# Rescheduling of the side work (scores, retention, top-k rounds, final-norm lead) around the output-projection window

A Trainium2 kernel in raw Bass, reviewed for correctness before it was run.

## The reference

~~~python
import math
import jax, jax.numpy as jnp
from jax import lax
import numpy as np
D_MODEL = 1024
BATCH = 1
SEQ = 1024
DEPTH = 2
S5_WIDTH = 256
S5_GROUP = 16
S5_GROUPS = S5_WIDTH // S5_GROUP
S5_STATE = 64
S5_DT_MIN = 0.001
S5_DT_MAX = 0.1
DSA_HEADS = 8
DSA_HEAD_DIM = 64
DSA_WIDTH = DSA_HEADS * DSA_HEAD_DIM
DSA_KV_DIM = 64
IDX_HEADS = 4
IDX_DIM = 64
DSA_TOPK_MAX = 256
Q_BLOCK = 128
RET_HEADS = 4
RET_HEAD_DIM = 64
RET_WIDTH = RET_HEADS * RET_HEAD_DIM
RET_CHUNK = 128
ROPE_BASE = 10000.0
REL_BUCKETS = 32
REL_MAX_DIST = 128
D_FF = ((8 * D_MODEL // 3 + 255) // 256) * 256
MIX_WIDTH = S5_WIDTH + DSA_WIDTH + RET_WIDTH
IN_SPLITS = (S5_WIDTH,
             DSA_WIDTH, DSA_KV_DIM, DSA_KV_DIM,
             IDX_HEADS * IDX_DIM, IDX_DIM, IDX_HEADS,
             RET_WIDTH, RET_WIDTH, RET_WIDTH, RET_WIDTH)
IN_WIDTH = sum(IN_SPLITS)
RMS_EPS = 1e-6
GN_EPS = 1e-6
NEG_INF = -1e30
kernel_name = "hybrid_s5_dsa_retention_trunk"
def rmsnorm(x, g):
    xf = x.astype(jnp.float32)
    y = xf * lax.rsqrt(jnp.mean(xf * xf, axis=-1, keepdims=True) + RMS_EPS)
    return (y * g.astype(jnp.float32)).astype(x.dtype)
def t5_bucket(dist):
    n = jnp.maximum(dist, 0)
    max_exact = REL_BUCKETS // 2
    nf = jnp.maximum(n, 1).astype(jnp.float32)
    large = max_exact + (jnp.log(nf / max_exact) / math.log(REL_MAX_DIST / max_exact)
                         * (REL_BUCKETS - max_exact)).astype(jnp.int32)
    large = jnp.minimum(large, REL_BUCKETS - 1)
    return jnp.where(n < max_exact, n, large)
def rotary(x, pos):
    half = x.shape[-1] // 2
    inv = ROPE_BASE ** (-jnp.arange(half, dtype=jnp.float32) / half)
    ang = pos.astype(jnp.float32)[:, None] * inv[None, :]
    cos = jnp.cos(ang)[None, :, None, :]
    sin = jnp.sin(ang)[None, :, None, :]
    x1, x2 = x[..., :half], x[..., half:]
    return jnp.concatenate([x1 * cos - x2 * sin, x2 * cos + x1 * sin], axis=-1)
def s5_mixer(u, a_re, a_im, log_dt, b_re, b_im, c_re, c_im, d_skip, glu_w, glu_b):
    bsz, seq, _ = u.shape
    f32 = jnp.float32
    uf = u.astype(f32).reshape(bsz, seq, S5_GROUPS, S5_GROUP)
    ar, ai = a_re.astype(f32), a_im.astype(f32)
    dt = jnp.exp(log_dt.astype(f32))[:, None]
    mag = jnp.exp(ar * dt)
    ang = ai * dt
    abr, abi = mag * jnp.cos(ang), mag * jnp.sin(ang)
    den = ar * ar + ai * ai
    nr, ni = abr - 1.0, abi
    cr = (nr * ar + ni * ai) / den
    ci = (ni * ar - nr * ai) / den
    br, bi = b_re.astype(f32), b_im.astype(f32)
    bbr = cr[..., None] * br - ci[..., None] * bi
    bbi = cr[..., None] * bi + ci[..., None] * br
    xr = jnp.einsum('blgp,gnp->blgn', uf, bbr)
    xi = jnp.einsum('blgp,gnp->blgn', uf, bbi)
    a_r = jnp.broadcast_to(abr, (1, seq, S5_GROUPS, S5_STATE))
    a_i = jnp.broadcast_to(abi, (1, seq, S5_GROUPS, S5_STATE))
    def combine(e1, e2):
        a1r, a1i, b1r, b1i = e1
        a2r, a2i, b2r, b2i = e2
        return (a2r * a1r - a2i * a1i,
                a2r * a1i + a2i * a1r,
                a2r * b1r - a2i * b1i + b2r,
                a2r * b1i + a2i * b1r + b2i)
    _, _, hr, hi = lax.associative_scan(combine, (a_r, a_i, xr, xi), axis=1)
    y = (jnp.einsum('blgn,gpn->blgp', hr, c_re.astype(f32))
         - jnp.einsum('blgn,gpn->blgp', hi, c_im.astype(f32))
         + d_skip.astype(f32)[None, None] * uf)
    y = jax.nn.gelu(y.reshape(bsz, seq, S5_WIDTH))
    y = y * jax.nn.sigmoid(y @ glu_w.astype(f32) + glu_b.astype(f32))
    return y.astype(u.dtype)
def dsa_attention(q, k, v, q_idx, k_idx, w_idx, rel_bias):
    f32 = jnp.float32
    bsz, seq = q.shape[0], q.shape[1]
    k_sel = min(DSA_TOPK_MAX, seq // 4)
    n_blk = seq // Q_BLOCK
    def to_blocks(a):
        return jnp.swapaxes(a.reshape((bsz, n_blk, Q_BLOCK) + a.shape[2:]), 0, 1)
    kidx = k_idx.astype(f32)
    key_pos = jnp.arange(seq, dtype=jnp.int32)
    scale = DSA_HEAD_DIM ** -0.5
    def block(args):
        qb, qib, wb, start = args
        q_pos = start + jnp.arange(Q_BLOCK, dtype=jnp.int32)
        dots = jnp.einsum('bqhd,bsd->bqhs', qib.astype(f32), kidx) * (IDX_DIM ** -0.5)
        score = jnp.einsum('bqhs,bqh->bqs', jax.nn.relu(dots), wb.astype(f32)) * (IDX_HEADS ** -0.5)
        causal = key_pos[None, None, :] <= q_pos[None, :, None]
        score = jnp.where(causal, score, NEG_INF)
        _, sel = lax.top_k(score, k_sel)
        flat = sel.reshape(bsz, Q_BLOCK * k_sel, 1)
        kg = jnp.take_along_axis(k, flat, axis=1).reshape(bsz, Q_BLOCK, k_sel, DSA_KV_DIM)
        vg = jnp.take_along_axis(v, flat, axis=1).reshape(bsz, Q_BLOCK, k_sel, DSA_KV_DIM)
        dist = q_pos[None, :, None] - sel
        bias = jnp.moveaxis(rel_bias[t5_bucket(dist)], -1, 2)
        logits = (jnp.einsum('bqhd,bqkd->bqhk', qb, kg).astype(f32) * scale
                  + bias.astype(f32))
        logits = jnp.where((dist >= 0)[:, :, None, :], logits, NEG_INF)
        p = jax.nn.softmax(logits, axis=-1).astype(v.dtype)
        return jnp.einsum('bqhk,bqkd->bqhd', p, vg)
    starts = jnp.arange(n_blk, dtype=jnp.int32) * Q_BLOCK
    out = lax.map(block, (to_blocks(q), to_blocks(q_idx), to_blocks(w_idx), starts))
    return jnp.swapaxes(out, 0, 1).reshape(bsz, seq, DSA_WIDTH)
def retention(q, k, v, g, gn_w):
    f32 = jnp.float32
    bsz, seq, _ = q.shape
    nc = seq // RET_CHUNK
    pos = jnp.arange(seq, dtype=jnp.int32)
    shp = (bsz, seq, RET_HEADS, RET_HEAD_DIM)
    qf = rotary(q.astype(f32).reshape(shp), pos)
    kf = rotary(k.astype(f32).reshape(shp), pos) * (RET_HEAD_DIM ** -0.5)
    vf = v.astype(f32).reshape(shp)
    cshp = (bsz, nc, RET_CHUNK, RET_HEADS, RET_HEAD_DIM)
    qc, kc, vc = qf.reshape(cshp), kf.reshape(cshp), vf.reshape(cshp)
    gamma = 1.0 - 2.0 ** (-5.0 - jnp.arange(RET_HEADS, dtype=f32))
    log_g = jnp.log(gamma)
    i = jnp.arange(RET_CHUNK, dtype=f32)
    diff = i[:, None] - i[None, :]
    decay = jnp.where(diff >= 0, jnp.exp(log_g[:, None, None] * jnp.maximum(diff, 0.0)), 0.0)
    qk = jnp.einsum('bnihd,bnjhd->bnhij', qc, kc) * decay[None, None]
    inner = jnp.einsum('bnhij,bnjhd->bnihd', qk, vc)
    wk = jnp.exp(log_g[:, None] * (RET_CHUNK - 1.0 - i)[None, :])
    kv = jnp.einsum('bnjhd,hj,bnjhe->bnhde', kc, wk, vc)
    g_chunk = jnp.exp(log_g * RET_CHUNK)[None, :, None, None]
    def step(state, kv_n):
        return g_chunk * state + kv_n, state
    init = jnp.zeros((bsz, RET_HEADS, RET_HEAD_DIM, RET_HEAD_DIM), f32)
    _, prev = lax.scan(step, init, jnp.swapaxes(kv, 0, 1))
    prev = jnp.swapaxes(prev, 0, 1)
    wq = jnp.exp(log_g[:, None] * (i + 1.0)[None, :])
    cross = jnp.einsum('bnihd,bnhde->bnihe', qc, prev) * wq.T[None, None, :, :, None]
    o = (inner + cross).reshape(shp)
    mu = jnp.mean(o, axis=-1, keepdims=True)
    var = jnp.mean(jnp.square(o - mu), axis=-1, keepdims=True)
    o = ((o - mu) * lax.rsqrt(var + GN_EPS)).reshape(bsz, seq, RET_WIDTH) * gn_w.astype(f32)
    return (jax.nn.silu(g.astype(f32)) * o).astype(q.dtype)
def setup_inputs(seed: int = 0) -> dict:
    key = jax.random.key(seed)
    ks = jax.random.split(key, 24)
    f32 = jnp.float32
    nrm = lambda k, s: jax.random.normal(k, s, f32)
    G, N, P = S5_GROUPS, S5_STATE, S5_GROUP
    lo, hi = math.log(S5_DT_MIN), math.log(S5_DT_MAX)
    return {
        "x": nrm(ks[0], (BATCH, SEQ, D_MODEL)),
        "w_in": nrm(ks[1], (DEPTH, D_MODEL, IN_WIDTH)) * D_MODEL ** -0.5,
        "w_out": nrm(ks[2], (DEPTH, MIX_WIDTH, D_MODEL)) * MIX_WIDTH ** -0.5,
        "norm_mix": 1.0 + 0.02 * nrm(ks[3], (DEPTH, D_MODEL)),
        "ssm_a_re": -0.5 + 0.01 * nrm(ks[4], (DEPTH, G, N)),
        "ssm_a_im": math.pi * jnp.arange(N, dtype=f32)[None, None, :] + 0.01 * nrm(ks[5], (DEPTH, G, N)),
        "ssm_log_dt": lo + (hi - lo) * jax.random.uniform(ks[6], (DEPTH, G), f32),
        "ssm_b_re": nrm(ks[7], (DEPTH, G, N, P)) * (2.0 * P) ** -0.5,
        "ssm_b_im": nrm(ks[8], (DEPTH, G, N, P)) * (2.0 * P) ** -0.5,
        "ssm_c_re": nrm(ks[9], (DEPTH, G, P, N)) * (2.0 * N) ** -0.5,
        "ssm_c_im": nrm(ks[10], (DEPTH, G, P, N)) * (2.0 * N) ** -0.5,
        "ssm_d": nrm(ks[11], (DEPTH, G, P)),
        "ssm_glu_w": nrm(ks[12], (DEPTH, S5_WIDTH, S5_WIDTH)) * S5_WIDTH ** -0.5,
        "ssm_glu_b": 0.01 * nrm(ks[13], (DEPTH, S5_WIDTH)),
        "rel_bias": 0.5 * nrm(ks[14], (REL_BUCKETS, DSA_HEADS)),
        "ret_gn": 1.0 + 0.02 * nrm(ks[15], (DEPTH, RET_WIDTH)),
        "norm_ffn": 1.0 + 0.02 * nrm(ks[16], (DEPTH, D_MODEL)),
        "w_ffn_in": nrm(ks[17], (DEPTH, D_MODEL, 2 * D_FF)) * D_MODEL ** -0.5,
        "w_ffn_out": nrm(ks[18], (DEPTH, D_FF, D_MODEL)) * D_FF ** -0.5,
        "norm_final": 1.0 + 0.02 * nrm(ks[19], (D_MODEL,)),
    }
def reference(x, w_in, w_out, norm_mix, ssm_a_re, ssm_a_im, ssm_log_dt, ssm_b_re, ssm_b_im,
              ssm_c_re, ssm_c_im, ssm_d, ssm_glu_w, ssm_glu_b, rel_bias, ret_gn,
              norm_ffn, w_ffn_in, w_ffn_out, norm_final):
    bsz, seq, _ = x.shape
    split_pts = [int(s) for s in np.cumsum(IN_SPLITS)[:-1]]
    for l in range(DEPTH):
        h = rmsnorm(x, norm_mix[l])
        proj = h @ w_in[l]
        (u, dq, dk, dv, iq, ik, iw, rq, rk, rv, rg) = jnp.split(proj, split_pts, axis=-1)
        y_a = s5_mixer(u, ssm_a_re[l], ssm_a_im[l], ssm_log_dt[l], ssm_b_re[l], ssm_b_im[l],
                       ssm_c_re[l], ssm_c_im[l], ssm_d[l], ssm_glu_w[l], ssm_glu_b[l])
        y_b = dsa_attention(dq.reshape(bsz, seq, DSA_HEADS, DSA_HEAD_DIM), dk, dv,
                            iq.reshape(bsz, seq, IDX_HEADS, IDX_DIM), ik, iw, rel_bias)
        y_c = retention(rq, rk, rv, rg, ret_gn[l])
        mix = jnp.concatenate([y_a, y_b.astype(x.dtype), y_c], axis=-1)
        x = x + mix @ w_out[l]
        h = rmsnorm(x, norm_ffn[l])
        gate, up = jnp.split(h @ w_ffn_in[l], 2, axis=-1)
        x = x + (jax.nn.silu(gate) * up) @ w_ffn_out[l]
    return rmsnorm(x, norm_final)
_drawn_inputs = setup_inputs
def setup_inputs(seed=0):
    import zlib
    import numpy as np
    out = dict(_drawn_inputs(seed))
    spreads = {}
    factors = {'ssm_a_re': 64.0,
     'ssm_a_im': 24.32,
     'ssm_log_dt': 200.0,
     'ssm_b_re': 32.616,
     'ssm_b_im': 33.512,
     'ssm_c_re': 32.768,
     'ssm_c_im': 33.16,
     'ssm_glu_b': 64.0,
     'ret_gn': 5.481,
     'norm_final': 22.936,
     'norm_ffn': 3.91}
    for name, (base, spread) in spreads.items():
        noise = np.random.default_rng([zlib.crc32(name.encode()), seed]).standard_normal(out[name].shape)
        drawn = base * np.exp(spread * noise) if base else spread * noise
        out[name] = __import__('jax').numpy.asarray(drawn.astype(out[name].dtype))
    for name, factor in factors.items():
        out[name] = (out[name] * factor).astype(out[name].dtype)
    return out
~~~

## The kernel before

This version passed the check below.

Parts that the change does not touch are left out, as marked.

~~~python
from contextlib import ExitStack
import numpy as np
import concourse.bass as bass
from concourse import mybir
ALU = mybir.AluOpType
ACTF = mybir.ActivationFunctionType
F32 = mybir.dt.float32
F32R = mybir.dt.float32r
AX_X = mybir.AxisListType.X
ds = bass.ds
P = 128
T, D, DEPTH = 1024, 1024, 2
HALF = 512
KT = D // P
TT = HALF // P
NB = T // P
D_FF = 2816
FF_CHUNKS = (4, 6, 6, 6)
TOPK = 256
HEADS, DH = 8, 64
PAIRS = HEADS // 2
IDX_HEADS = 4
RH = 4
BUCKETS = 32
EPS = 1e-6
NONCAUSAL = -1e38
TAKEN = -3e38
MASKED = -1e31
S5_STEPS = 8
NK = [P * (b + 1) for b in range(NB)]
BLOCK_ROUNDS = [max(0, min(n - TOPK, TOPK)) // 8 for n in NK]
C_Q, C_K, C_V, C_IQ, C_IK, C_IW, C_RET = 256, 768, 832, 896, 1152, 1216, 1220
U_VK, U_II, U_IQ, U_RET, U_Q, N_PROJ = 2, 3, 4, 6, 14, 18
N_OUT = 8
FFN = []
for _c, _n in enumerate(FF_CHUNKS):
    for _f in range(_n):
        if _c == 0 or _f:
            FFN.append(("gate", _c, _f))
        FFN.append(("up", _c, _f))
    if _c + 1 < len(FF_CHUNKS):
        FFN.append(("gate", _c + 1, 0))
    FFN += [("down", _c, _m) for _m in range(KT)]
LAST_CHUNK = len(FF_CHUNKS) - 1
FFN_AT = [sum(FF_CHUNKS[:c]) for c in range(len(FF_CHUNKS))]
UNITS = 4 * (N_PROJ + N_OUT + len(FFN))
GROUPS = {"A": (0, 1), "B": (1, 1), "C": (2, 2), "D": (4, 2), "E": (6, 1), "F": (7, 1),
          "C0": (2, 1), "C1": (3, 1), "D0": (4, 1), "D1": (5, 1)}
RET_BANKS = "ABEF"
def cost(step):
    if step[0] == "round":
        return 2.2 * (NK[step[1]] + 150) / 1000
    return {"dma": 1.0, "diag": 1.0, "s5_prep": 3.0, "scores": 7.0}.get(step[0], 5.0)
def weave(main, side, first=0, last=None):
    last = len(main) if last is None else last
    total = sum(cost(s) for s in side) or 1.0
    out, n, spent = [], 0, 0.0
    for i, unit in enumerate(main):
        out.append(unit)
        share = 0.0 if i < first else min(1.0, (i + 1 - first) / (last - first)) * total
        while n < len(side) and spent + cost(side[n]) / 2 <= share:
            spent += cost(side[n])
            out.append(side[n])
            n += 1
    return out + side[n:]
def blend(steps, others):
    out, n = [], 0
    for i, step in enumerate(steps):
        out.append(step)
        while n < len(others) and (n + 1) * len(steps) <= (i + 1) * len(others):
            out.append(others[n])
            n += 1
    return out + others[n:]
def rounds(b, first=0, last=None):
    return [("round", b, r) for r in range(first, BLOCK_ROUNDS[b] if last is None else last)]
def retention_steps(l, h, first=0, last=15):
    return [("retention", l, h, s) for s in range(first, last)]
def score_steps(l, h):
    blocks = range(max(2, TT * h), TT * (h + 1))
    n = 2 * len(blocks)
    return [("scores", l, h, s) for s in range(n + 1)]
def param_steps(l):
    return [("dma", "params", l, n) for n in range(10)] + [("dma", "s5_params", l, n) for n in range(8)]
def step_pairs(l, h):
    return 2 if (l, h) == (0, 0) else 1
def attend_steps(l, h, b):
    return [("attend", l, h, b, j, s) for j in range(0, PAIRS, step_pairs(l, h)) for s in range(2)]
def plan():
    counter = [0]
    def window(kind, l, h):
        n = {"proj": N_PROJ, "mixout": N_OUT, "ffn": len(FFN)}[kind]
        u = counter[0]
        counter[0] += n
        return [(kind, l, h, i, u + i) for i in range(n + 1)]
    def scales():
        return [("rstd", None), ("diag",), ("spread", "row")]
    out = [("boot", t) for t in range(TT + 1)]
    out += [("rstd", "boot"), ("diag",), ("spread", "fill"), ("fillnorm", "xs", 0, 0, "tmp")]
    main = window("proj", 0, 0)
    side = [("boot", t) for t in range(TT + 1, NB + 2)] + [("bias", s) for s in range(3)]
    out += weave(main[:4], blend(param_steps(0), side)) + main[4:5] + [("rstd", "boot"), ("diag",)]
    sc = score_steps(0, 0)
    out += main[5:6] + [("s5_set", 0, 0), ("s5_set", 0, 1)]
    for n in range(3):
        out += main[6 + n:7 + n] + [sc[n], ("s5_set", 0, 2 + n)]
    out += weave(main[9:15], rounds(2, 0, 4) + sc[3:4] + rounds(2, 4, 10) + sc[4:] + rounds(2, 10) + rounds(3, 0, 8))
    out += main[15:16] + [("spread", "fill")] + retention_steps(0, 0, 0, 2) + main[16:17]
    out += retention_steps(0, 0, 2, 3) + main[17:18]
    drain = main[18:]
    main = window("proj", 0, 1)
    out += [("fillnorm", "xa", 0, main[0][-1], "tmp")] + drain
    out += [("dma", "store_x1_first", main[0][-1]), ("dma", "load_bias", 0), ("dma", "store_x0", 0)]
    s5 = [("s5", 0, s) for s in range(16)]
    ret = blend(retention_steps(0, 0, 3), [("s5_prep", 0, n) for n in range(6)])
    out += weave(main[:14], blend(ret + s5, rounds(3, 8, 16)), 0)
    att = [attend_steps(0, 0, b) for b in range(TT)]
    side = blend(att[0] + att[1] + att[2], rounds(3, 16)) + att[3] + [("attend_end", 0, 0, s) for s in range(2)]
    out += weave(main[14:], side, 0, 6)
    out += [("dma", "load_x0", 0)]
    def late(l):
        sc = score_steps(l, 1)
        ret = retention_steps(l, 1)
        side = [sc[0], ret[0], sc[1], ret[1], sc[2]] + blend(sc[3:] + ret[2:], rounds(4))
        for b in range(TT, NB):
            side += blend(attend_steps(l, 1, b), rounds(b + 1) if b + 1 < NB else [])
        return side + [("attend_end", l, 1, s) for s in range(2)]
    def mix_and_ffn(l, h, side, lead=()):
        mix = window("mixout", l, h)
        ffn = window("ffn", l, h)
        n_mix = round(len(side) * 7 / (7 + len(ffn) - 10))
        got = mix[:1] + list(lead) + weave(mix[1:N_OUT], side[:n_mix], 0, N_OUT - 2)
        got += [("fillraw", DEPTH + l, 0)] + mix[N_OUT:] + [("fillraw", DEPTH + l, 1), ("sums", "inside")]
        got += ffn[:1] + scales() + weave(ffn[1:], side[n_mix:], 0, len(ffn) - 11)
        if (l, h) == (0, 0):
            for n, step in enumerate(param_steps(1)[:10]):
                got.insert(got.index(ffn[45 + 2 * n]), step)
        return got
    out += [("fillmix", 0, 0, counter[0])] + mix_and_ffn(0, 0, late(0))
    main = window("mixout", 0, 1)
    out += main[:1] + [("sums", None)]
    side = [("rstd", None), ("diag",), ("spread", "fill")] + [("dma", "load_xa", n) for n in range(4)] + param_steps(1)[10:14]
    out += weave(main[1:N_OUT], side)
    drain = main[N_OUT:]
    main = window("proj", 1, 0)
    out += [("fillnorm", "xa", 1, main[0][-1], "scratch")] + drain
    side = [("sums", None), ("rstd", None), ("diag",)] + param_steps(1)[14:]
    out += weave(main[:8], side + [("s5_set", 1, s) for s in range(5)])
    sc = score_steps(1, 0)
    out += weave(main[8:15], sc[:3] + blend(rounds(2, 0, 12), sc[3:])) + main[15:16] + [("spread", "fill")]
    out += weave(main[16:18], rounds(2, 12))
    ffn = window("ffn", 0, 1)
    out += [("fillnorm", "xs", DEPTH, ffn[0][-1], "tmp")] + main[18:]
    side = blend(retention_steps(1, 0), rounds(3, 0, 16)) + attend_steps(1, 0, 0)
    side += blend(attend_steps(1, 0, 1), rounds(3, 16))
    for b in range(2, TT):
        side += attend_steps(1, 0, b)
    side += [("attend_end", 1, 0, s) for s in range(2)]
    out += weave(ffn, side, 0, len(ffn) - 10)
    main = window("proj", 1, 1)
    out += [("sums", "inside")] + main[:1] + scales() + [("dma", "swap_x", main[0][-1])]
    out += weave(main[1:N_PROJ], [("s5_prep", 1, n) for n in range(6)] + [("s5", 1, s) for s in range(16)], 0, 15)
    out += [("fillmix", 1, 0, counter[0])] + main[N_PROJ:]
    out += mix_and_ffn(1, 0, late(1))
    side = [("final", 0, t) for t in range(TT + 2)]
    out += mix_and_ffn(1, 1, side, [("dma", "load_final", 0), ("sums", None), ("rstd", "final0")])
    out += [("sums", None), ("rstd", "final1")]
    out += [("final", 1, t) for t in range(TT + 2)]
    assert counter[0] == UNITS
    return out
PLAN = plan()
GEMMS = {"proj": N_PROJ, "mixout": N_OUT, "ffn": len(FFN)}
UNIT = [step[:4] for step in PLAN if step[0] in GEMMS and step[3] < GEMMS[step[0]]]
def unit_bank(kind, i):
    return "AB"[i % 2]
def unit_width(u):
    kind, _, _, i = UNIT[u]
    return P * FF_CHUNKS[FFN[i][1]] if kind == "ffn" and FFN[i][0] == "down" else 1024
def deferred(kind, l, h):
    return (kind, l, h) == ("proj", 1, 1) or kind == "ffn" and (l, h) != (0, 1)
def mix_order(l):
    return (2, 3, 4, 5, 6, 0, 1, 7) if l else (0, 1, 6, 7, 2, 3, 4, 5)
def unit_pieces(u):
    kind, _, _, i = UNIT[u]
    return 2 if kind == "proj" and i == U_VK else 1
LOADED = []
for _u in range(UNITS):
    LOADED.append((LOADED[_u - 3] if _u >= 3 else 0) + 16 * unit_pieces(_u))
def boot_blocks(t):
    first = t - (t > TT)
    last = TT * (1 + (t > TT))
    return first if first < last else None, first - 1 if first > last - TT else None
class Counts:
    def __init__(self):
        self.count = {}
    def add(self, sem, n=1):
        self.count[sem] = self.count.get(sem, 0) + n
        return self.count[sem]
    def now(self, sem):
        return self.count.get(sem, 0)
def constants():
    f = np.float32
    parts = {}
    parts["ident"] = np.eye(P, dtype=f)
    parts["ones"] = np.ones((P, P), f)
    parts["noncausal"] = np.triu(np.full((P, P), NONCAUSAL, f), 1)
    parts["quads"] = np.kron(np.eye(4, dtype=f), np.ones((32, 32), f))
    inv = (f(10000.0) ** (-np.arange(32, dtype=f) / f(32))).astype(f)
    ang = (np.arange(T, dtype=f)[:, None] * inv[None, :]).astype(f).astype(np.float64)
    for n, fn in (("cos", np.cos), ("sin", np.sin)):
        parts[n] = fn(ang).astype(f).reshape(NB, P, 32).transpose(1, 0, 2).reshape(P, NB * 32)
    gamma = 1.0 - 2.0 ** (-5.0 - np.arange(RH, dtype=np.float64))
    lg = np.log(gamma)
    i = np.arange(P, dtype=np.float64)
    diff = i[None, :] - i[:, None]
    dec = np.where(diff[None] >= 0, np.exp(lg[:, None, None] * np.maximum(diff, 0.0)[None]), 0.0)
    parts["decay"] = (dec * 0.125).astype(f).transpose(1, 0, 2).reshape(P, RH * P)
    parts["wk"] = (np.exp(lg[None, :] * (P - 1.0 - i)[:, None]) * 0.125).astype(f)
    wq = np.exp(lg[:, None] * (i + 1.0)[None, :])
    parts["wq"] = np.stack([np.repeat(wq[2 * t:2 * t + 2], 64, axis=0) for t in range(2)], 1).astype(f).reshape(P, 2 * P)
    gc = np.exp(lg * P)
    parts["gchunk"] = np.stack([np.repeat(gc[2 * t:2 * t + 2], 64) for t in range(2)], 1).astype(f)
    dist = np.maximum(255 - np.arange(384), 0)
    nf = np.maximum(dist, 1).astype(f)
    large = 16 + (np.log(nf / f(16)).astype(f) / f(np.log(8.0)) * f(16)).astype(np.int32)
    bucket = np.where(dist < 16, dist, np.minimum(large, BUCKETS - 1))
    hot = np.zeros((P, 384), f)
    hot[bucket, np.arange(384)] += 1.0
    hot[BUCKETS - 1, :] -= 1.0
    parts["buckets"] = hot[:, ::-1]
    at, n = {}, 0
    for k, a in parts.items():
        at[k] = (n, a.shape[1])
        n += a.shape[1]
    return np.ascontiguousarray(np.concatenate(list(parts.values()), 1)), at
def build_trunk(nc, x, w_in, w_out, norm_mix, a_re, a_im, log_dt, b_re, b_im, c_re, c_im, ssm_d, glu_w,
                glu_b, rel_bias, ret_gn, norm_ffn, w_ffn_in, w_ffn_out, norm_final, const, out, at):
    ctx = ExitStack()
    with ctx:
        def sb(name, shape, dt=F32, where=None):
            return (where or ctx).enter_context(nc.sbuf_tensor(name, shape, dt))
        n_const = at["buckets"][0]
        cst = sb("cst", [P, n_const])
        def table(name):
            o, n = at[name]
            return cst[:, o:o + n]
        ident, ones = table("ident"), table("ones")
        bias_win = sb("bias_win", [P, HEADS, 256])
        with ExitStack() as place:
            low = sb("w_lo", [P, 3, 1024], F32R, place)
        w_raw = sb("w_raw", [P, 3, 1024])
        w_hi = sb("w_hi", [P, 2, 1024], F32R)
        h_hi = sb("h_hi", [P, KT, HALF], F32R)
        h_lo = sb("h_lo", [P, KT, HALF], F32R)
        xs = sb("xs", [P, KT, HALF])
        uy = sb("uy", [P, 2, T])
        qT = sb("qT", [P, PAIRS, HALF])
        kT = sb("kT", [P, T])
        ikT = sb("ikT", [P, T])
        iqT = sb("iqT", [P, 2, HALF])
        vw = sb("vw", [P, NB, P])
        scores_ = sb("scores", [P, 3328])
        tmp = sb("tmp", [P, 4, HALF])
        ssq = sb("ssq", [P, HALF])
        with ExitStack() as place:
            a_hi = sb("a_hi", [P, 6, HALF], F32R, place)
            a_lo = sb("a_lo", [P, 6, HALF], F32R, place)
        area = sb("area", [P, 6144])
        mixed = sb("mixed", [P, 3072])
        scratch = sb("scratch", [P, 6144])
        gains = sb("gains", [P, 2 * DEPTH, KT])
# ... lines 271 to 294 left out
        Z = part(area, 0, (2, 8, 4, 32), "p (c m q e) -> p c m q e", c=2, m=8, q=4)
# ... lines 296 to 321 left out
        Z = (part(scores_, 1280, (2, 8, 4, 32), "p (c m q e) -> p c m q e", c=2, m=8, q=4), Z)
# ... lines 323 to 344 left out
        psum = ctx.enter_context(nc.psum_tensor("psum", [P, 4096], F32))
        x_dram = nc.dram_tensor("x_half", [2, P, KT * HALF], F32).ap()
        bias_dram = nc.dram_tensor("bias_rows", [HEADS, 384], F32).ap()
# ... lines 348 to 374 left out
        sems = {n: ctx.enter_context(nc.semaphore(n)) for n in names}
# ... lines 376 to 383 left out
        def _(eng):
            st = Counts()
            def load(u):
# ... lines 387 to 393 left out
                if kind == "mixout":
                    sources = [rows_out[l, :, :, i * P:(i + 1) * P]]
                elif kind == "ffn":
                    what, c, f = FFN[i]
                    o = (FFN_AT[c] + f) * P
# ... lines 399 to 466 left out
            for step in PLAN:
                what = step[0]
                if what in GEMMS:
# ... lines 470 to 481 left out
                    if i < GEMMS[kind]:
                        load(u + 3)
                    if kind == "ffn" and i and FFN[i - 1][0] == "down":
                        st.add("x_added")
                        _, c, m = FFN[i - 1]
# ... lines 487 to 498 left out
                    if kind == "mixout" and i:
                        st.add("x_added")
                        st.add("square_ready")
                elif step[:2] == ("dma", "load_bias"):
                    eng.wait_ge(sems["bias_stored"], 16)
                    eng.dma_start(bias_win[:, :, :], bass.AP(tensor=bias_dram.tensor, offset=1, ap=[
                        [1, P], [384, HEADS], [1, 256]])).then_inc(sems["bias_loaded"], 16)
                elif what in ("fillnorm", "fillmix"):
                    st.add("h_lo_dve", KT // 2)
                elif what == "fillraw" and step[2]:
                    st.add("h_lo_dve", KT)
                elif step[:2] == ("dma", "store_x1_first"):
                    eng.wait_ge(sems["boot_dve"], TT)
                    eng.wait_ge(sems["boot_act"], TT)
                    eng.dma_start(x_tiles(1, 0, KT), xa).then_inc(sems["x1_stored"], 16)
                elif step[:2] == ("dma", "store_x0"):
                    eng.wait_ge(sems["norm_tmp"], KT)
                    for g in range(2):
                        store_group(g, 0)
                elif step[:2] == ("dma", "load_x0"):
                    eng.wait_ge(sems["mat_ready"], TT)
                    for g in range(2):
                        load_group(g, 0)
                elif step[:2] == ("dma", "load_xa"):
                    a = 2 * step[2]
                    eng.dma_start(xa[:, a:a + 2, :], x_tiles(0, a, a + 2)).then_inc(sems["xa_loaded"], 16)
                elif step[:2] == ("dma", "params"):
                    params(*step[2:])
                elif step[:2] == ("dma", "s5_params"):
                    s5_params(*step[2:])
                elif step[:2] == ("dma", "swap_x"):
                    eng.wait_ge(sems["h_lo_dve"], st.now("h_lo_dve"))
                    for g in range(2):
                        store_group(g, 1)
                    for g in range(2):
                        load_group(g, 0)
                elif step[:2] == ("dma", "load_final"):
                    eng.dma_start(x_final, x_tiles(0, 0, KT)).then_inc(sems["final_loaded"], 16)
                    eng.dma_start(gain_row, norm_final.rearrange("(o c) -> o c", o=1).to_broadcast([P, D])).then_inc(
# ... lines 538 to 543 left out
            for e in range(3):
                eng.wait_ge(sems[f"out_stored{e}"], 16 * len(range(e, NB, 3)))
        @block.gpsimd
        def _(eng):
# ... lines 548 to 600 left out
            for step in PLAN:
# ... lines 602 to 607 left out
                elif what == "fillraw" and step[2]:
                    st.add("h_hi_ready", KT)
                elif what == "fillmix":
                    for k in mix_order(step[1]):
                        tile_lo(k, mix_source(step[2], k))
                elif what in GEMMS:
# ... lines 614 to 616 left out
                    if kind == "mixout" and i:
                        add_square(i - 1)
                    if kind == "ffn" and i:
                        did, c, f = FFN[i - 1]
                        if did == "gate" and deferred(kind, l, h):
# ... lines 622 to 644 left out
        def _(eng):
# ... lines 646 to 727 left out
            def mixout(l, h, i, u):
                if i < N_OUT:
                    prep(u + 1)
                if i:
                    st.add("x_added")
                    square(i - 1, xs[:, i - 1, :])
            def ffn(l, h, i, u):
                did, c, f = FFN[i - 1] if i else (None, 0, 0)
                later = deferred("ffn", l, h)
                if did == "gate" and not later:
                    eng.wait_ge(sems["unit_done"], u)
                    if st.now("atmp_ready"):
                        eng.wait_ge(sems["atmp_ready"], st.now("atmp_ready"))
                    act(gate, bank(unit_bank("ffn", i - 1)), ACTF.Silu).then_inc(sems["gate_ready"], 1)
                if i < len(FFN):
                    prep(u + 1)
                if did == "gate" and later:
# ... lines 745 to 766 left out
            def boot(t):
# ... lines 768 to 779 left out
                if done is not None:
                    st.add("boot_turned")
                    if done % 2:
                        eng.wait_ge(sems["boot_turned"], st.now("boot_turned"))
                        c = (done % TT) * P
                        act((xs, xa)[done // TT][:, :, c:c + P], bank("D").rearrange("p (k c) -> p k c", k=KT),
                            ACTF.Copy).then_inc(sems["boot_act"], 1)
            def rstd(which):
                act(act_one[:, :], ones[:, 0:1], ACTF.Sqrt)
                eng.wait_ge(sems["mean_ready"], st.add("mean_ready"))
                st.add("rstd_ready")
                dst = tokf[:, int(which[-1]), :] if which in ("final0", "final1") else tok4[:, :]
                act(dst, tok4[:, :], ACTF.Sqrt).then_inc(sems["rstd_ready"], 1)
            def s5_set(l, s):
# ... lines 794 to 804 left out
            def s5(l, s):
# ... lines 806 to 810 left out
                if s < 14 and r == 1:
                    for c, g in enumerate("CD"):
                        eng.wait_ge(sems[f"v_turned_{g.lower()}"], st.add(f"v_turned_{g.lower()}"))
                        act(Vt[:, :, c, :], bank(g).rearrange("p (m s) -> p m s", m=8), ACTF.Copy).then_inc(
# ... lines 815 to 821 left out
                if s == 15:
                    for n, g in enumerate("CD"):
                        eng.wait_ge(sems[f"glu_{g.lower()}"], st.add(f"glu_{g.lower()}"))
                        for m in range(2):
# ... lines 826 to 834 left out
            def turned_out(at_, nk):
                for n, g in enumerate(at_.banks):
                    c = "cd"[n % 2]
                    eng.wait_ge(sems[f"turned_{c}"], st.add(f"turned_{c}"))
# ... lines 839 to 842 left out
            def attend(l, h, b, j, s):
# ... lines 844 to 849 left out
                if j == 0 and not first:
                    row_factors(at_)
                for n, g in enumerate(at_.banks):
                    i = 2 * j + n
                    eng.wait_ge(sems["nmax_ready"], st.add("nmax_ready"))
                    act(at_.prob[:, n, 0:nk], bank(g, 0, nk), ACTF.Exp, scale=-1.0, bias=nmax[:, i:i + 1],
                        accum_out=rsum[:, i:i + 1]).then_inc(sems["p_ready"], 1)
            def attend_end(l, h, s):
                if s == 0:
                    turned_out(attention[l, h], NK[TT * (h + 1) - 1])
# ... lines 860 to 896 left out
            for step in PLAN:
                what = step[0]
                if what == "boot":
                    boot(step[1])
                elif what == "sums":
                    st.add("sums_ready")
                elif what == "rstd":
                    rstd(step[1])
                elif what == "fillnorm":
                    if step[2:4] == (0, 0):
# ... lines 907 to 915 left out
                elif what == "fillraw":
# ... lines 917 to 919 left out
                    if step[2]:
                        st.add("tile_read", KT - 1)
                        st.add("h_lo_dve", KT)
                elif what == "fillmix":
                    for k in mix_order(step[1]):
                        if k == 2:
# ... lines 926 to 939 left out
                elif what == "mixout":
                    mixout(*step[1:])
                elif what == "ffn":
                    ffn(*step[1:])
                elif what == "bias" and step[1] == 2:
                    eng.wait_ge(sems["brow_ready"], 1)
# ... lines 946 to 955 left out
                elif what == "attend":
                    attend(*step[1:])
                elif what == "attend_end":
                    attend_end(*step[1:])
                elif what == "retention":
                    retention(*step[1:])
        @block.vector
        def _(eng):
            st = Counts()
            tt, ts, stt = eng.tensor_tensor, eng.tensor_scalar, eng.scalar_tensor_tensor
            MUL, ADD, SUB, MAX = ALU.mult, ALU.add, ALU.subtract, ALU.max
# ... lines 967 to 977 left out
            def boot(t):
                _, done = boot_blocks(t)
                if done is not None:
                    st.add("boot_turned")
                    if done % 2 == 0:
                        eng.wait_ge(sems["boot_turned"], st.now("boot_turned"))
                        c = (done % TT) * P
                        eng.tensor_copy((xs, xa)[done // TT][:, :, c:c + P],
                                        bank("C").rearrange("p (k c) -> p k c", k=KT)).then_inc(sems["boot_dve"], 1)
            def rstd(which):
                if which == "boot":
                    eng.wait_ge(sems["tok_ready"], st.add("tok_ready", TT))
# ... lines 990 to 1005 left out
            def fillnorm(src, gain, u, where):
# ... lines 1007 to 1033 left out
                st.add("h_lo_dve", KT // 2)
            def fillmix(l, h):
                for k in mix_order(l):
                    tile_lo(k, mix_source(h, k))
# ... lines 1038 to 1070 left out
            def mixout(l, h, i, u):
                if i:
# ... lines 1073 to 1077 left out
                    st.add("ssq_added", int(0 < m < KT - 1))
            def ffn(l, h, i, u):
                did, c, f = FFN[i - 1] if i else (None, 0, 0)
                g = unit_bank("ffn", i - 1)
                later = deferred("ffn", l, h)
                if did == "gate" and later:
                    eng.wait_ge(sems["unit_done"], u)
# ... lines 1085 to 1111 left out
            def scores(l, h, s):
# ... lines 1113 to 1115 left out
                if s == 1:
                    eng.wait_ge(sems["const_loaded"], 16)
                    eng.wait_ge(sems["vw_ready"], 2 * l + h + 1)
                for r, g in enumerate("CD"):
                    i = 2 * pair + r
                    w = vw[:, b, 64 + i:65 + i]
# ... lines 1122 to 1157 left out
            def attend(l, h, b, j, s):
                at_, nk = attention[l, h], NK[b]
                first = j == 0 and b == TT * h
                if s == 0:
                    if j == 0 and not first:
                        row_sums(at_)
                    return
                for n, g in enumerate(at_.banks):
                    i, c = 2 * j + n, "cd"[n % 2]
                    eng.wait_ge(sems[f"logits_{c}"], st.add(f"logits_{c}"))
# ... lines 1168 to 1170 left out
                if j == 0 and not first:
                    block_out(at_, b - 1)
            def attend_end(l, h, s):
                if s == 0:
                    row_sums(attention[l, h])
                else:
                    block_out(attention[l, h], TT * (h + 1) - 1)
            def retention(l, h, s):
# ... lines 1179 to 1209 left out
                if 4 <= s <= 8:
                    c = s - 4
                    if c < TT:
                        dec = table("decay").rearrange("p (a r i) -> p a r i", a=2, r=2)
                        for r, g in enumerate("EF"):
                            eng.wait_ge(sems["qk_full"], st.add("qk_full"))
                            tt(inner(c)[:, :, r, :], bank(g, 0, 256).rearrange("p (a i) -> p a i", a=2), dec[:, :, r, :],
# ... lines 1217 to 1252 left out
            PR, PI = 20, 30
            RR, RI = 40, 48
# ... lines 1255 to 1450 left out
            for step in PLAN:
                what = step[0]
                if what == "boot":
                    boot(step[1])
                elif what == "rstd":
                    rstd(step[1])
                elif what == "diag":
                    diag()
# ... lines 1459 to 1463 left out
                elif what == "fillraw":
                    for k in range(5, KT) if step[2] else range(5):
                        raw_lo(k, step[1])
                elif what == "fillmix":
                    fillmix(*step[1:3])
                elif what == "proj":
                    proj(*step[1:])
                elif what == "mixout":
                    mixout(*step[1:])
                elif what == "ffn":
                    ffn(*step[1:])
                elif what == "s5_set":
                    s5_set(*step[1:])
# ... lines 1477 to 1480 left out
                elif what == "scores":
                    scores(*step[1:])
                elif what == "round":
                    top_round(*step[1:])
                elif what == "attend":
                    attend(*step[1:])
                elif what == "attend_end":
                    attend_end(*step[1:])
                elif what == "retention":
                    retention(*step[1:])
# ... lines 1491 to 1493 left out
        def _(eng):
# ... lines 1495 to 1508 left out
            def leave(g, sem, n=1):
                count = st.add(sem, n)
                first, banks = GROUPS[g]
                for b in range(first, first + banks):
                    kept[b] = [(sem, count)]
            def unit(g, u, sem, last=False):
                hi, lo = w_hi[:, u % 2, :], w_lo(u)
                eng.wait_ge(sems["hi_ready"], u + 1)
# ... lines 1517 to 1520 left out
                if fresh[0]:
                    order, low_by = fresh[0]
                    fresh[0] = None
                    for n, k in enumerate(order):
                        eng.wait_ge(sems["h_hi_ready"], st.add("h_hi_ready"))
                        mm(out_, hi[:, k * P:(k + 1) * P], h_hi[:, k, :], n == 0, False)
                        mm(out_, lo[:, k * P:(k + 1) * P], h_hi[:, k, :], False, False)
                    if inside[0]:
                        inside[0] = False
                        sums()
                    for n, k in enumerate(order):
                        by = low_by[k % 2]
                        eng.wait_ge(sems[by], st.add(by))
# ... lines 1534 to 1552 left out
            def ret_unit(i, u):
                n, j = divmod(i - U_RET, 4)
                hi, lo = w_hi[:, u % 2, :], w_lo(u)
                eng.wait_ge(sems["weights_ready"], u + 1)
                for t, g in enumerate(RET_BANKS):
                    if j == 0:
                        take(g)
# ... lines 1560 to 1566 left out
                if j == 3:
                    for t, g in enumerate(RET_BANKS):
                        leave(g, "rin_dve" if t % 2 else "rin_act")
            def proj(l, h, i, u):
                if i == N_PROJ:
                    return
                if U_RET <= i < U_Q:
                    ret_unit(i, u)
                    return
                unit(unit_bank("proj", i), u, "proj_out", i == N_PROJ - 1)
                out_at[i, h] = st.now("proj_out")
                if i == U_II + 1:
# ... lines 1579 to 1584 left out
            def mixout(l, h, i, u):
                if i < N_OUT:
                    unit(unit_bank("mixout", i), u, "x_added", i == N_OUT - 1)
            def ffn(l, h, i, u):
                if i == len(FFN):
                    if h == 0:
                        fresh[0] = range(KT), by_both
# ... lines 1592 to 1594 left out
                what, c, f = FFN[i]
                g = unit_bank("ffn", i)
                if what == "gate":
                    unit(g, u, "gated" if deferred("ffn", l, h) else "gate_ready")
                elif what == "up":
                    unit(g, u, "atmp_ready")
                else:
                    n = FF_CHUNKS[c]
# ... lines 1603 to 1619 left out
            def boot(t):
# ... lines 1621 to 1636 left out
                leave(g, "boot_act" if put % 2 else "boot_dve")
            def sums():
                eng.wait_ge(sems["ssq_added"], st.add("ssq_added", KT - 2))
                eng.wait_ge(sems["square_ready"], st.add("square_ready", KT))
# ... lines 1641 to 1664 left out
            def s5(l, s):
# ... lines 1666 to 1668 left out
                if s == 14:
                    eng.wait_ge(sems["y_ready"], st.now("y_ready"))
                    for n, g in enumerate("CD"):
                        take(g)
                        for m in range(2):
# ... lines 1674 to 1681 left out
                if r == 0:
                    eng.wait_ge(sems["z_ready"], st.add("z_ready"))
                    for c, g in enumerate("CD"):
                        take(g)
                        for m in range(8):
# ... lines 1687 to 1729 left out
            def scores(l, h, s):
# ... lines 1731 to 1739 left out
                for a in range(0, NK[b], 512):
                    n = min(512, NK[b] - a)
                    for r, g in enumerate("CD"):
                        rows_ = slice(64 * r, 64 * r + 64)
                        ins = mm(bank(g, a, a + n), iqT[rows_, pair, q], ikT[rows_, a:a + n], True, True)
# ... lines 1745 to 1768 left out
            def attend(l, h, b, j, s):
# ... lines 1770 to 1794 left out
                else:
                    for n, g in enumerate(at_.banks):
                        c = "cd"[n % 2]
                        take(g)
# ... lines 1799 to 1801 left out
                        leave(g, f"pt{c}_ready")
            def attend_end(l, h, s):
                if s == 0:
                    at_ = attention[l, h]
                    values(at_, TT * (h + 1) - 1, PAIRS - at_.pairs)
                    row_factors(at_)
            def retention(l, h, s):
                def small(c):
                    cols = slice(c * P, (c + 1) * P)
                    for r, g in enumerate("EF"):
                        rows_ = slice(64 * r, 64 * r + 64)
                        take(g)
# ... lines 1814 to 1817 left out
                if s == 2:
                    eng.wait_ge(sems["rot_ready"], st.add("rot_ready"))
                    for i, (g, sem, after) in enumerate((("C", "rq_turned", "rq_ready"), ("D", "rk_turned", "rk_ready"))):
                        take(g)
                        for a in range(2):
# ... lines 1823 to 1894 left out
            for step in PLAN:
                what = step[0]
                if what == "boot":
                    boot(step[1])
                elif what == "sums":
                    if step[1] == "inside":
                        inside[0] = True
                    else:
                        sums()
                elif what == "rstd":
                    st.add("mean_ready", int(step[1] == "boot"))
                elif what == "spread":
                    spread(step[1])
                elif what == "fillnorm":
                    fresh[0] = range(KT), by_both
                elif what == "fillmix":
                    fresh[0] = mix_order(step[1]), by_both
                elif what == "fillraw" and step[2]:
# ... lines 1913 to 1915 left out
                elif what == "mixout":
                    mixout(*step[1:])
                elif what == "ffn":
                    ffn(*step[1:])
                elif what == "bias" and step[1] == 0:
                    eng.wait_ge(sems["rel_loaded"], 32)
# ... lines 1922 to 1930 left out
                elif what == "attend":
                    attend(*step[1:])
                elif what == "attend_end":
                    attend_end(*step[1:])
                elif what == "retention":
                    retention(*step[1:])
                elif what == "final":
                    final(*step[1:])
_INS = ['x', 'w_in', 'w_out', 'norm_mix', 'ssm_a_re', 'ssm_a_im', 'ssm_log_dt', 'ssm_b_re', 'ssm_b_im',
        'ssm_c_re', 'ssm_c_im', 'ssm_d', 'ssm_glu_w', 'ssm_glu_b', 'rel_bias', 'ret_gn', 'norm_ffn',
        'w_ffn_in', 'w_ffn_out', 'norm_final']
def kernel(**inputs):
# ... lines 1943 to 1948 left out
    for name in _INS:
        a = _np.ascontiguousarray(inputs[name])
        arrays[f"in_{name}_dram"] = a
        args.append(nc.dram_tensor(f"in_{name}_dram", a.shape, _mybir.dt.from_np(a.dtype), kind="ExternalInput").ap())
    tables, at = constants()
    arrays["tables_dram"] = tables
    args.append(nc.dram_tensor("tables_dram", tables.shape, _mybir.dt.float32, kind="ExternalInput").ap())
    args.append(nc.dram_tensor("out_0_dram", (1, T, D), _mybir.dt.float32, kind="ExternalOutput").ap())
# ... lines 1957 to 1960 left out
~~~

## The change

The plan builder stops weaving a share of the late side work into the mixout window. It now gives each mixout unit a short explicit list of steps. For the late halves these lists hold the first six of the nine index-score steps of the second half, the first two retention steps and six top-k rounds of block 4, and everything else moves under the FFN. The last half passes its final-norm preparation through the same `lead` list. The aim is a mixout window that is not held up by long vector work, with the remaining steps spread over the longer FFN window.

~~~diff
--- before.py
+++ after.py
@@ -119,24 +119,27 @@
     out += [("dma", "load_x0", 0)]
     def late(l):
         sc = score_steps(l, 1)
         ret = retention_steps(l, 1)
-        side = [sc[0], ret[0], sc[1], ret[1], sc[2]] + blend(sc[3:] + ret[2:], rounds(4))
+        lead = [[sc[0], ret[0]], [sc[1], ret[1]], sc[2:3]]
+        lead += [sc[n:n + 1] + rounds(4, 2 * n - 6, 2 * n - 4) for n in range(3, 6)]
+        side = blend(sc[6:] + ret[2:], rounds(4, 6))
         for b in range(TT, NB):
             side += blend(attend_steps(l, 1, b), rounds(b + 1) if b + 1 < NB else [])
-        return side + [("attend_end", l, 1, s) for s in range(2)]
-    def mix_and_ffn(l, h, side, lead=()):
+        return side + [("attend_end", l, 1, s) for s in range(2)], lead
+    def mix_and_ffn(l, h, side, lead):
         mix = window("mixout", l, h)
         ffn = window("ffn", l, h)
-        n_mix = round(len(side) * 7 / (7 + len(ffn) - 10))
-        got = mix[:1] + list(lead) + weave(mix[1:N_OUT], side[:n_mix], 0, N_OUT - 2)
+        got = mix[:1]
+        for n, unit in enumerate(mix[1:N_OUT]):
+            got += [unit] + (lead[n] if n < len(lead) else [])
         got += [("fillraw", DEPTH + l, 0)] + mix[N_OUT:] + [("fillraw", DEPTH + l, 1), ("sums", "inside")]
-        got += ffn[:1] + scales() + weave(ffn[1:], side[n_mix:], 0, len(ffn) - 11)
+        got += ffn[:1] + scales() + weave(ffn[1:], side, 0, len(ffn) - 11)
         if (l, h) == (0, 0):
             for n, step in enumerate(param_steps(1)[:10]):
                 got.insert(got.index(ffn[45 + 2 * n]), step)
         return got
-    out += [("fillmix", 0, 0, counter[0])] + mix_and_ffn(0, 0, late(0))
+    out += [("fillmix", 0, 0, counter[0])] + mix_and_ffn(0, 0, *late(0))
     main = window("mixout", 0, 1)
     out += main[:1] + [("sums", None)]
     side = [("rstd", None), ("diag",), ("spread", "fill")] + [("dma", "load_xa", n) for n in range(4)] + param_steps(1)[10:14]
     out += weave(main[1:N_OUT], side)
@@ -159,11 +162,11 @@
     main = window("proj", 1, 1)
     out += [("sums", "inside")] + main[:1] + scales() + [("dma", "swap_x", main[0][-1])]
     out += weave(main[1:N_PROJ], [("s5_prep", 1, n) for n in range(6)] + [("s5", 1, s) for s in range(16)], 0, 15)
     out += [("fillmix", 1, 0, counter[0])] + main[N_PROJ:]
-    out += mix_and_ffn(1, 0, late(1))
+    out += mix_and_ffn(1, 0, *late(1))
     side = [("final", 0, t) for t in range(TT + 2)]
-    out += mix_and_ffn(1, 1, side, [("dma", "load_final", 0), ("sums", None), ("rstd", "final0")])
+    out += mix_and_ffn(1, 1, side, [[("dma", "load_final", 0), ("sums", None), ("rstd", "final0")]])
     out += [("sums", None), ("rstd", "final1")]
     out += [("final", 1, t) for t in range(TT + 2)]
     assert counter[0] == UNITS
     return out
~~~

## The check

The check is the build for the chip, then a run in the instruction-level simulator with its race detector on. The run must end, and the outputs must be finite and agree with the reference within bounds. The ways it can end:

A. it passes
B. a data race: two accesses to the same memory (SBUF, PSUM or DRAM) that nothing orders, a PSUM bank conflict among them
C. a semaphore race: a wait that different increments can meet, or an increment or clear that is not ordered with a wait and can change what the wait sees
D. deadlock or hang: instructions wait on each other for ever, whether the build finds the cycle, the simulator stops, or the run times out
E. NaN or inf turns up in an output or on the way
F. wrong values: finite, but they differ from the reference by more than the check allows
G. a read of memory that was never written or still holds another tile's data, or an access out of bounds
H. the build refuses the kernel: no space, an operand or instruction that the hardware rules do not allow, or a check of the builder such as low-precision accumulation
I. the chip stops the program with an error

## The review, before the run

Only `plan()` changes. Every engine walks the same `PLAN` and keeps its own `Counts`, so what matters is each step's place relative to the steps that reuse its buffers and banks.

**Late score steps.** `score_steps(l, 1)` covers blocks 4 to 7, so n = 8 and there are 9 steps. Step s fills C/D on the PE and the vector engine consumes it at s+1. Block 4 is therefore complete after `sc[2]`. The first `rounds(4, 0, 2)` follows `sc[3]`, as it did before. Safe.

**Round coverage.** `BLOCK_ROUNDS[4]` is 32. The lead slices are 0–2, 2–4 and 4–6, and `rounds(4, 6)` gives 6–31. Nothing is lost or repeated.

**Step coverage.** `sc[0..5]` and `ret[0..1]` go to the lead, `sc[6:]` and `ret[2:]` to the side, in the old relative order. The lead has six lists for seven units, so none is dropped.

**Score storage.** 640+768+896+1024 = 3328 columns, so all four blocks have their own space in `scores_`.

**Banks across the window border.** Previously `sc[7]` was left in C/D while `sums`, `rstd` and `spread` ran. Now it is `sc[5]`. The structure is the same, and mixout keeps to A/B.

**`param_steps(1)` inserts.** They are located by `got.index(ffn[...])` and are unaffected.

**Final steps.** Old `n_mix` was round(6·7/74) = 1, so only `("final", 0, 0)` moves out of the mixout window, and it moves later, after its rstd. `load_final` is also later in the sync queue. Both look safe.

**Sum-of-squares buffer in the last half: least trust.** `ffn(1, 0)` leaves the sum of squares of half 0 in `ssq`. The pending `("sums", None)` must reduce it before the next window starts a new sum. The old code emitted `mix[:1] + list(lead)`, giving mix0, load_final, sums, rstd, mix1. The new loop does `got += [unit] + lead[n]` over `mix[1:N_OUT]`, giving mix0, mix1, load_final, sums, rstd.

Step mix1 is not idle for this buffer. On the scalar engine `mixout` with i = 1 runs `square(i - 1, xs[:, i - 1, :])`, the first square of the new half. The counts point to the layout: 8 squares, KT − 2 = 6 adds, and `int(0 < m < KT - 1)`. So m = 0 very likely starts `ssq` directly, m = 1..6 are added, and m = 7 is read separately by the PE.

The scalar engine learns of a pending reduction only through `elif what == "sums": st.add("sums_ready")`. With sums after mix1, `square(0)` sees the old count. It then has no wait on this reduction.

On the PE the order is unit 0, unit 1, sums. `square(0)` needs only `x_added` for unit 0, so it can write while unit 1 is still running. The PE waits for `ssq_added` plus 6 and `square_ready` plus 8. Both totals are met by the squares of `ffn(1, 0)`, so they do not order the new write either. The scalar engine's `mean_ready` wait in `rstd` comes after `square(0)` and protects only m ≥ 1.

This leaves a scalar write and a PE read of `ssq` unordered. The likely value would also be wrong: one new square in place of half 0's sum.

The other schedules respect the rule. `mixout(0, 1)` has `main[:1] + [("sums", None)]`. The FFN windows that `mix_and_ffn` builds and `proj(1, 1)` use `"inside"`. In `proj(1, 0)` no squares are produced.

**What could close it.** The bodies of `square` and `add_square` are not shown. If squares 0 and 1 were both staged and `ssq` first written at m = 1, the move would be harmless. The separate `sums_ready` count on the scalar engine argues against that: in `mixout(0, 1)` `square(0)` precedes `rstd`, so the count is needed there exactly if `square(0)` overwrites `ssq`. If `sums` used bank B, a deadlock through the release of unit 1 would be possible.

Numerics, shapes and dtypes are unchanged.

Chances: A 14%, B 70%, C 2%, D 6%, E 1%, F 5%, G 1%, H 1%, I 0%.

Forecast: B.

## The result

The version failed with a data race.

~~~text
RaceCondition: Single-core race (core 0)
WRITE(ssq) without proper synchronization with prior op READ(ssq) which is PE instruction #9818, but this WRITE is only synchronized with PE instructions through #9793.
Prior Instruction I-22215 :  PE Matmult wait:S[rbc_ready]>=16 out=[dt.float32@psum_set+3584:[[4096, 128], [1, 1]]] in=[dt.float32@cst_set+128:[[1798, 128], [1, 1]], dt.float32@ssq_set:[[512, 128], [1, 128]]] start_tensor_calc=True stop_tensor_calc=False tile_size=(128, 128) tile_position=(0, 0) 
Current Instruction I-5206 : ACT Activation wait:S[sums_ready]>=5 out=[dt.float32@ssq_set:[[512, 128], [1, 512]]] in=[dt.float32@xs_set:[[4096, 128], [1, 512]], 0, 1, 0] func=ActivationFunctionType.Square  update:S[square_ready]++1
~~~

## The repair

A later version passed the same check. Against the failing version:

~~~diff
--- before.py
+++ after.py
@@ -114,29 +114,29 @@
     ret = blend(retention_steps(0, 0, 3), [("s5_prep", 0, n) for n in range(6)])
     out += weave(main[:14], blend(ret + s5, rounds(3, 8, 16)), 0)
     att = [attend_steps(0, 0, b) for b in range(TT)]
     side = blend(att[0] + att[1] + att[2], rounds(3, 16)) + att[3] + [("attend_end", 0, 0, s) for s in range(2)]
     out += weave(main[14:], side, 0, 6)
     out += [("dma", "load_x0", 0)]
     def late(l):
         sc = score_steps(l, 1)
         ret = retention_steps(l, 1)
-        lead = [[sc[0], ret[0]], [sc[1], ret[1]], sc[2:3]]
+        lead = [[], [sc[0], ret[0]], [sc[1], ret[1]], sc[2:3]]
         lead += [sc[n:n + 1] + rounds(4, 2 * n - 6, 2 * n - 4) for n in range(3, 6)]
         side = blend(sc[6:] + ret[2:], rounds(4, 6))
         for b in range(TT, NB):
             side += blend(attend_steps(l, 1, b), rounds(b + 1) if b + 1 < NB else [])
         return side + [("attend_end", l, 1, s) for s in range(2)], lead
     def mix_and_ffn(l, h, side, lead):
         mix = window("mixout", l, h)
         ffn = window("ffn", l, h)
-        got = mix[:1]
-        for n, unit in enumerate(mix[1:N_OUT]):
+        got = []
+        for n, unit in enumerate(mix[:N_OUT]):
             got += [unit] + (lead[n] if n < len(lead) else [])
         got += [("fillraw", DEPTH + l, 0)] + mix[N_OUT:] + [("fillraw", DEPTH + l, 1), ("sums", "inside")]
         got += ffn[:1] + scales() + weave(ffn[1:], side, 0, len(ffn) - 11)
         if (l, h) == (0, 0):
             for n, step in enumerate(param_steps(1)[:10]):
                 got.insert(got.index(ffn[45 + 2 * n]), step)
         return got
     out += [("fillmix", 0, 0, counter[0])] + mix_and_ffn(0, 0, *late(0))
     main = window("mixout", 0, 1)
~~~

## Which parts matter

Each of these was run through the same check:

- only the part of the repair at lines 123 to 123 (from `lead = [[sc[0], ret[0]], [sc[1], ret[1]], sc[2:3]]`) of the failing version: failed with a data race, as before
- only the part of the repair at lines 132 to 133 (from `got = mix[:1]`) of the failing version: passed the check

## Why

**The fault.** It is the place of the reduction of `ssq` in the last mixout window. The lead of `mix_and_ffn(1, 1, ...)` holds `("sums", None)`, which reduces the sum of squares that `ffn(1, 0)` left in `ssq`. The old builder emitted `mix[:1] + list(lead)`, so the order was unit 0, sums, unit 1.

The new builder starts with `got = mix[:1]` and then runs `for n, unit in enumerate(mix[1:N_OUT])` with `got += [unit] + ...`. The first lead list now follows `mix[1]`: unit 0, unit 1, `load_final`, sums, rstd.

The scalar engine's step for i = 1 runs `square(i - 1, xs[:, i - 1, :])`. The tool's write matches it: a `Square` of 512 columns at the start of `xs`, writing all 512 columns of `ssq`. So square 0 overwrites the buffer.

**The semaphore count.** For its squares the scalar engine counts reductions with `st.add("sums_ready")` at each `sums` step. In plan order the first six are:

1. inside the first `mix_and_ffn`
2. after unit 0 of `mixout(0, 1)`
3. in the side of `proj(1, 0)`
4. before `proj(1, 1)`
5. at the end of `mixout(1, 0)`
6. the lead of `mixout(1, 1)`

Square 0 of the last window needs the sixth. It came before that step, so it carries `wait:S[sums_ready]>=5`, as the message prints. The fifth reduction is an older one and does not protect the sixth.

**The read.** The prior instruction is a PE matmul that reads the first 128 columns of `ssq` against one column of the ones table (offset 128 of `cst`). That is a sums matmul. In PE program order it comes after unit 1. Besides the fifth `sums_ready`, the write most likely waits for the add of unit 0 (the body of `square` is left out). By the message it is ordered after PE work through #9793 but not after #9818.

The gap of 25 would fit 24 matmuls of unit 1 (eight tiles, three products each) followed by the first sums matmul. Part of the body of `unit` is left out, so this is consistent rather than counted.

**The repair.** The lines that cure it are `got = []` and `for n, unit in enumerate(mix[:N_OUT])`. The first lead list again follows unit 0, so the sums step precedes unit 1 on every engine. By the code, square 0 then waits for the sixth `sums_ready`. Run alone, these lines passed.

This is a real ordering and not a silenced check. The write is placed after the reduction that it could otherwise overtake.

The change to `lead = [[], [sc[0], ret[0]], ...` has nothing to do with the race. It touches only the two `late(l)` windows, whose leads hold no sums, and keeps their steps after the units they followed in the failing version. Run alone, it failed as before. The loop change without it moves those steps one unit earlier, and that also passed.

**Not settled.** The check stopped at the race, so no run shows which values the failing order would give. Most of `sums`, and the body of `square`, are left out. The increment of `sums_ready` after the last read of `ssq` is therefore inferred from the passing runs.

## On a chip

Yes, very likely. The Trainium skill's architecture overview says that engines run in parallel and that unsynchronised access to the same memory is a real hazard. By the code, the scalar engine could overwrite `ssq` while the PE still runs unit 1, so the final norm of the first half could use squares of the wrong data; no run on a chip is shown.

## The review in hindsight

The review forecast B and named the pair of accesses that the tool reported. The deciding step was to write out the new order, "mix0, mix1, load_final, sums, rstd", and then to ask what the scalar engine does in step i = 1. That led to `square(i - 1, xs[:, i - 1, :])` and to the stale `sums_ready` count.

It inferred from the counts (8 squares, KT − 2 adds) that square 0 writes `ssq` directly although the body of `square` is left out, and the tool's write confirms this. The comparison with `main[:1] + [("sums", None)]` in `mixout(0, 1)` supported it.

It could have gone one step further by counting the `sums` steps that precede square 0 in the plan, which gives the wait value 5 that the message prints. Its side suspicion of a deadlock "if `sums` used bank B" does not hold for the reported matmul: its output starts at column 3584 of PSUM, which is bank 7, while unit 1 uses group B, bank 1.

## What to carry to other kernels

When a schedule builder is rewritten, check where the first list of inserted steps lands, before or after the next unit, for every caller and not only for the one the rewrite was shaped around. Where a wait value is a running count of earlier steps in the plan, moving the awaited step behind the step that waits for it need not raise an error in the builder: the wait then counts up to the previous event. For each moved reduction, find the next writer of its buffer and confirm that the writer's wait counts that very reduction.
